# A change to a kernel

A Trainium2 kernel in raw Bass for eight cores. Each change is traced through the code before it is run; then its result is given, and at the end why.

## The inputs

From the reference program:

~~~python
D_MODEL = 1024
BATCH = 1
SEQ = 512
DEPTH = 1
CHUNK = 64
D_MIX = D_MODEL
D_SSM = D_MIX // 2
SSM_GROUP = 16
N_SSM_GROUPS = D_SSM // SSM_GROUP
SSM_STATE = 64
D_CONV = D_MIX - D_SSM
CONV_WIDTH = 31
D_IN_PROJ = D_SSM + 2 * D_CONV
PEER_HEADS = 8
PEER_KEYS = 128
PEER_EXPERTS = PEER_KEYS * PEER_KEYS
PEER_TOPK = 16
PEER_DKEY = 256
PEER_HALF = PEER_DKEY // 2
PEER_BLOCK = 128
EPS = 1e-6
DT_MIN = 0.001
DT_MAX = 0.1
kernel_name = "hybrid_s5_conformer_peer_block"
~~~

The reference program's inputs, by name, type and shape, before any split over the cores:

~~~text
x: float32 [1, 512, 1024]
norm1_g: float32 [1, 1024]
w_in: float32 [1, 1024, 1536]
lam_re: float32 [1, 32, 64]
lam_im: float32 [1, 32, 64]
log_dt: float32 [1, 32]
ssm_b_re: float32 [1, 32, 64, 16]
ssm_b_im: float32 [1, 32, 64, 16]
ssm_c_re: float32 [1, 32, 16, 64]
ssm_c_im: float32 [1, 32, 16, 64]
ssm_d: float32 [1, 512]
glu_w: float32 [1, 32, 16, 16]
glu_b: float32 [1, 512]
conv_w: float32 [1, 31, 512]
conv_b: float32 [1, 512]
conv_ln_g: float32 [1, 512]
conv_ln_b: float32 [1, 512]
w_out: float32 [1, 1024, 1024]
norm2_g: float32 [1, 1024]
peer_wq: float32 [1, 1024, 2048]
peer_k1: float32 [1, 128, 128]
peer_k2: float32 [1, 128, 128]
peer_u: float32 [1, 16384, 1024]
peer_v: float32 [1, 16384, 1024]
final_g: float32 [1024]
~~~

## The kernel

This version passes the check below. Parts that the changes do not touch are left out, as marked.

~~~python
from contextlib import ExitStack
import numpy as np
import concourse.bass as bass
from concourse import mybir
F32 = mybir.dt.float32
F32R = mybir.dt.float32r
U32 = mybir.dt.uint32
ALU = mybir.AluOpType
ACT = mybir.ActivationFunctionType
AX_X = mybir.AxisListType.X
CORES = 8
P = 128
D = 1024
T = 512
OWN = T // CORES
NC = D // P
BANK = 512
GROUPS, CH, STATE = 32, 16, 64
PAIRS = GROUPS // 2
D_SSM = GROUPS * CH
SUB = P // CH
NSUB = T // SUB
OWN_SUB = OWN // SUB
# ... lines 24 to 27 left out
HALF_SUB = SUB // 2
D_CONV = D - D_SSM
CT = D_CONV // P
WIDTH = 31
XC = 96
C0 = XC - OWN - (WIDTH - 1)
HEADS, KEYS, TOPK = 8, 128, 16
HP = HEADS // 2
EXPERTS = KEYS * KEYS
EPS = 1e-6
NEG = -3.0e38
U_SLOTS, V_SLOTS = 10, 11
BATCH = 4
V_LAG = BATCH + 1
ROUTE_AFTER = 1
# ... lines 43 to 49 stand in the diff
V_D = V_CW + CT * WIDTH
NV = V_D + CT
S_LR, S_LI, S_DT, S_BR, S_BI = (PAIRS * i for i in (0, 1, 2, 3, 3 + CH))
NS = S_BI + PAIRS * CH
PW = 2 * CH
QUADS = P // PW
TWO_PI = (6.28125, 0.0019350051879882812, 3.019916050e-07)
# ... lines 57 to 64 left out
REG_C = 21600
DVE_PARTS = 4
# ... lines 67 to 73 left out
    def step(self, ins):
        ins.then_inc(self.sem, 1)
        self.n += 1
        self.eng.wait_ge(self.sem, self.n)
# ... lines 78 to 83 left out
def build(nc, vecs, ssm, wdiag_d, cblk_d, bt_d, xw_d, xc_d, xr_d, winu_d, winc_d, wout_d, wq_d, bd_d, keys_d, g2_d, gf_d, u_tab, v_tab,
          out_d):
    with ExitStack() as ctx:
        def sb(name, shape, dt=F32):
            return ctx.enter_context(nc.sbuf_tensor(name, shape, dt))
        def sem(name):
            return ctx.enter_context(nc.semaphore(name))
        def sems(text):
            return map(sem, text.split())
# ... lines 93 to 99 stand in the diff
        keyT = sb("keyT", [P, 2, KEYS])
        bd = sb("bd", [P, CT, P])
        xr = sb("xr", [P, D])
        xn = sb("xn", [P, D])
        hc = sb("hc", [P, CT, XC])
        cv = sb("cv", [P, CT, OWN])
        cv_sq = sb("cv_sq", [P, CT, OWN])
        ln_std = sb("ln_std", [P, OWN])
        rstd = sb("rstd", [P, T // P])
        rstd_c = sb("rstd_c", [P, 1])
        ss2 = sb("ss2", [P, 4])
        x2T = sb("x2T", [P, NC, OWN])
        q_sb = sb("q_sb", [P, 4 * P])
        qT = sb("qT", [P, 2, P])
        dots = sb("dots", [P, HP, TOPK])
        gact = sb("gact", [P, HP, TOPK])
        gates = sb("gates", [P, HP, TOPK])
        eid = sb("eid", [P, HP, TOPK], U32)
        gstat = sb("gstat", [P, HP, 4])
# ... lines 119 to 142 stand in the diff
        own_s = [reg_b[:, i * 1024:(i + 1) * 1024].rearrange("p (a t) -> p a t", a=PAIRS) for i in range(4)]
        u_blk = own_s[3].rearrange("p (a q) t -> p a q t", q=QUADS)
        rot_a, rot_b = reg_b[:, 6656:7168], reg_b[:, 7168:7680]
        decay = reg_b[:, 6656:7680].rearrange("p (a t) -> p a t", a=PAIRS)
        wout = reg_b.rearrange("p (k n) -> p k n", k=NC)
        g2b, gfb, junk = (reg_b[:, i * 1024:(i + 1) * 1024] for i in range(3))
        v_lhs = reg_b[:, 3072:4096].rearrange("p (s k t) -> p s k t", s=LHS_SLOTS, k=BATCH)
# ... lines 150 to 158 left out
        topi = sb("topi", [P, 2, TOPK], U32)
        seli = sb("seli", [P, TOPK], U32)
        pos_u = sb("pos_u", [P, 2, TOPK], U32)
        TAB = PAIRS * (SUB + 1)
        with nc.sbuf_tensor("parts_c", [P, REG_C], F32R) as parts_c:
            pass
        reg_c = sb("reg_c", [P, REG_C])
# ... lines 166 to 177 left out
        rev_r, rev_i = (cut(PAIRS * SUB).rearrange("p (a k) -> p a k", a=PAIRS) for _ in range(2))
        small = cut(14 * PAIRS).rearrange("p (i a) -> p i a", i=14)
        m1_flat = cut(2 * PAIRS * P)
        m1 = m1_flat.rearrange("p (r a m) -> p r a m", r=2, a=PAIRS)
        ab_flat = cut(2 * PAIRS * P)
        ab_r, ab_i = (ab_flat[:, i * PAIRS * P:(i + 1) * PAIRS * P].rearrange("p (a j h) -> p a j h", a=PAIRS, j=SUB)
# ... lines 184 to 196 left out
        wdiag = reg_a[:, 8192:8192 + WIDTH * P].rearrange("p (k m) -> p k m", k=WIDTH)
        cprod = [reg_a[:, o:o + OWN * WIDTH].rearrange("p (t k) -> p t k", t=OWN) for o in (12288, 6144, 0)]
        wq = [reg[:, o:o + 4096].rearrange("p (k n) -> p k n", k=NC)
              for reg, o in ((reg_c, 0), (reg_a, 12288), (reg_a, 4096), (reg_a, 8192))]
        wq0_lo, wq0_hi = (parts_c[:, o:o + 4096].rearrange("p (k n) -> p k n", k=NC) for o in (0, 4096))
        x2_parts = parts_c[:, 8192:8192 + NC * P].rearrange("p (k e t) -> p k e t", k=NC, e=2)
        wc_hi, wc_lo = (parts_c[:, o:o + 4096].rearrange("p (a n) -> p a n", a=CT) for o in (9216, 13312))
        yc_hi, yc_lo = (parts_c[:, o:o + CT * P].rearrange("p (a e t) -> p a e t", a=CT, e=2) for o in (17408, 17920))
        uring = reg_c[:, 0:U_SLOTS * 1024].rearrange("p (s n) -> p s n", s=U_SLOTS)
        vring = reg_c[:, U_SLOTS * 1024:(U_SLOTS + V_SLOTS) * 1024].rearrange("p (s n) -> p s n", s=V_SLOTS)
        PS = ctx.enter_context(nc.psum_tensor("PS", [P, 8, BANK], F32))
        vec_in, prm_in, xc_in, misc_in, gb_in = sems("vec_in prm_in xc_in misc_in gb_in")
# ... lines 209 to 223 stand in the diff
        rev_done, abr_done, abi_done, turn_done, far_done, pw_done, ceff_done = sems(
            "rev_done abr_done abi_done turn_done far_done pw_done ceff_done")
        u_done, u_out, nat_out, uto_done, uto_out, own_in_done, bu_done, v_read = sems(
            "u_done u_out nat_out uto_done uto_out own_in_done bu_done v_read")
        scan_done, own_done, m1_part, m1_out, ut_done, us_out, z_done, z_read, hom_done = sems(
            "scan_done own_done m1_part m1_out ut_done us_out z_done z_read hom_done")
        y_done, y_out, gate_done, gsig_done, ys_done = sems("y_done y_out gate_done gsig_done ys_done")
        xcs_done, xcsq_done, msc_done, stdc_done, rstdc_done, v_done, g_done, gs_done, h_done, ht_done, hc_done = sems(
            "xcs_done xcsq_done msc_done stdc_done rstdc_done v_done g_done gs_done h_done ht_done hc_done")
        own_used, cv_done, mean_done, cen_done, cvsq_done, var_done, lnstd_done, hn_done, yc_done = sems(
            "own_used cv_done mean_done cen_done cvsq_done var_done lnstd_done hn_done yc_done")
        wo_done, x2_done, ss2_done, std2_done, rstd2_done, x2t_done, x2t_out, xn_done = sems(
            "wo_done x2_done ss2_done std2_done rstd2_done x2t_done x2t_out xn_done")
        q_done, q_out, qt_done, qt_out, s_done, s_used, top_done, eid_done, negmax_done, exp_done = sems(
            "q_done q_out qt_done qt_out s_done s_used top_done eid_done negmax_done exp_done")
        dots_done, gelu_done, lhs_done, v_used, u_used, peer_done, fin_done, fss_done, fstd_done, y_ready = sems(
            "dots_done gelu_done lhs_done v_used u_used peer_done fin_done fss_done fstd_done y_ready")
        out_stored = sem("out_stored")
        cprod_done, cprod_act, fss_sum, fgain_done, fgain_pool, frstd_done, y_scaled = sems(
# ... lines 243 to 247 left out
        def taps_of(a):
            own = hc[:, a, C0:C0 + OWN]
            w = vec[:, V_CW + a * WIDTH:V_CW + (a + 1) * WIDTH].rearrange("p (o k) -> p o k", o=1)
            return (bass.AP(tensor=own.tensor, offset=own.offset, ap=[*own.ap, [1, WIDTH]]),
                    w.broadcast_to([P, OWN, WIDTH]))
        def outer(k, c0):
            n = k.shape[-1]
            return (k.rearrange("p a (k o) -> p a k o", o=1).broadcast_to([P, PAIRS, n, CH]),
                    prm[:, c0:c0 + PAIRS * CH].rearrange("p (a o h) -> p a o h", a=PAIRS, o=1).broadcast_to(
                        [P, PAIRS, n, CH]))
        def turn_on(tt, step, r, i, n, more, ta, tb):
            lo, hi = slice(1, more + 1), slice(n + 1, n + more + 1)
            wr, wi = (x[:, :, n:n + 1].broadcast_to([P, PAIRS, more]) for x in (r, i))
            ta, tb = (x.rearrange("p (a k) -> p a k", a=PAIRS) for x in (ta, tb))
            tt(r[:, :, hi], r[:, :, lo], wr, ALU.mult)
            tt(ta, i[:, :, lo], wi, ALU.mult)
            tt(i[:, :, hi], r[:, :, lo], wi, ALU.mult)
            step(tt(tb, i[:, :, lo], wr, ALU.mult))
            tt(r[:, :, hi], r[:, :, hi], ta, ALU.subtract)
            step(tt(i[:, :, hi], i[:, :, hi], tb, ALU.add))
        def turn_back(tt, step, half):
# ... lines 269 to 273 left out
            step(tt(re, re, im, ALU.subtract))
            tt(s_r, s_r, s, ALU.mult)
            step(tt(s_i, s_i, c, ALU.mult))
            return tt(s_r, s_r, s_i, ALU.add)
        @block.sync
        def _(sp):
            for k in range(NC):
                sp.dma_start(xw[:, k, :], xw_d[:, k, :]).then_inc(chunk_in[k], 16)
                if k == 0:
                    sp.dma_start(vec[:], vecs).then_inc(vec_in, 16)
                sp.dma_start(winu[:, k, :], winu_d[:, k, :]).then_inc(chunk_in[k] if k else w0_in, 16)
# ... lines 285 to 288 left out
            sp.dma_start(xc, xc_d).then_inc(xc_in, 16)
# ... lines 290 to 293 left out
            sp.wait_ge(u_done, 4)
# ... lines 295 to 316 left out
        def _(pool):
            pool.iota(tab["kk"], [[0, PAIRS], [1, SUB + 1]], base=0, channel_multiplier=0,
                      allow_small_or_imprecise_dtypes=True).then_inc(pool_chain, 1)
            for at, n, base, each in ((0, OWN, 1, 1), (OWN, RUN, 0, SUB), (OWN + RUN, RUNS, 0, SUB * RUN)):
                pool.iota(steps[:, at:at + n], [[each, n]], base=base, channel_multiplier=0,
                          allow_small_or_imprecise_dtypes=True).then_inc(pool_chain, 1)
            pool.memset(ident[:], 0.0).then_inc(pool_chain, 1)
# ... lines 324 to 329 stand in the diff
            pool.wait_ge(pool_chain, 6)
            pool.affine_select(out=ident[:], in_=ident[:], compare_op=ALU.not_equal, fill=1.0, base=0,
                               pattern=[[-1, P]], channel_multiplier=1).then_inc(const_ok, 1)
            pool.affine_select(out=pair_eye[:], in_=pair_eye[:], compare_op=ALU.not_equal, fill=1.0, base=0,
                               pattern=[[-1, OWN]], channel_multiplier=1).then_inc(pool_chain, 1)
            pool.wait_ge(pool_chain, 7)
            pool.affine_select(out=pair_eye[:], in_=pair_eye[:], compare_op=ALU.not_equal, fill=1.0, base=-OWN,
# ... lines 337 to 355 stand in the diff
                pool.memset(far[:, :, 0:1], one)
                ins = pool.tensor_copy(far[:, :, 1:2], turn[:, :, OWN:OWN + 1])
            step(ins)
            for n, more in ((1, 1), (2, 2), (4, RUNS - 1 - 4)):
                turn_on(tt, step, far_r, far_i, n, more, spare[:, 0:PAIRS * more], spare[:, 384:384 + PAIRS * more])
            pool.wait_ge(mag_done, 1)
            for near, far in ((near_r, far_r), (near_i, far_i)):
# ... lines 363 to 367 left out
            for half in range(2):
                pool.wait_ge(scan_done, half + 1)
                turn_back(tt, step, half).then_inc(own_done, 1)
            pool.wait_ge(hc_done, 1)
            for a in (3, 2):
                tt(cprod[a - 1], *taps_of(a), ALU.mult).then_inc(cprod_done, 1)
# ... lines 374 to 384 stand in the diff
            for kind, n in order:
                hp, k = divmod(n, TOPK)
                if kind == "u":
                    if k % 8 == 0:
                        pool.wait_ge(eid_done, n // 8 + 1)
                    s = n_u % U_SLOTS
# ... lines 391 to 402 left out
            pool.wait_ge(fin_done, 1)
            pool.wait_ge(gb_in, 32)
            tt(junk[0:OWN, 0:BANK], xr[0:OWN, 0:BANK], gfb[0:OWN, 0:BANK], ALU.mult).then_inc(fgain_pool, 1)
        @block.scalar
        def _(act):
            act.wait_ge(warm_zero, 1)
# ... lines 409 to 422 stand in the diff
            act.activation(small[:, 0, :], prm[:, S_DT:S_DT + PAIRS], ACT.Exp).then_inc(dt_done, 1)
            for k in range(1, 3):
                window_chunk(k)
            act.wait_ge(angle_done, 1)
            act.activation(tab["mag"], tab["exps"], ACT.Exp).then_inc(trig_done, 1)
            act.activation(tab["sin"], tab["red"], ACT.Sin).then_inc(trig_done, 1)
            act.activation(tab["sinh"], tab["half"], ACT.Sin).then_inc(trig_done, 1)
# ... lines 430 to 452 stand in the diff
            for j2 in range(2):
                act.activation(
                    uT.rearrange("p a (c j i) -> p j a c i", c=OWN_SUB, j=2)[:, j2],
                    PS[:, 4 + 2 * j2, :].rearrange("p (i a c) -> p a c i", i=HALF_SUB, a=CT)[:, :, 32 - OWN_SUB:32],
                    ACT.Copy).then_inc(uto_out, 1)
            def decay_table(n):
                act.wait_ge(m1_part, nth_table(n))
                act.activation(m1[:, n // 4, (n % 4) * 4:(n % 4) * 4 + 4, :].rearrange("p a m -> p (a m)"),
                               PS[:, 6 + n % 2, :], ACT.Copy).then_inc(m1_out, 1)
            def sub_inputs(n):
                act.wait_ge(ut_done, n + 1)
                for e in range(2):
                    for j2 in range(2):
                        src = PS[e * 64:(e + 1) * 64, 6 + n % 2, :].rearrange("p (a j c) -> p a j c", a=4, j=2)
                        dst = u_sub[j2 * 64:(j2 + 1) * 64].rearrange("p (a e) c -> p a e c", e=2)
                        act.activation(dst[:, 4 * n:4 * n + 4, e, 0:PAST], src[:, :, j2, 0:PAST], ACT.Copy
# ... lines 469 to 473 left out
            act.activation(g_sig, PS[0:XC, 5, :], ACT.Sigmoid, scale=rstd_c[0:XC]).then_inc(gs_done, 1)
            act.wait_ge(ht_done, 1)
            act.activation(hc[:].rearrange("p a t -> p (a t)"), PS[:, 7, 0:CT * XC], ACT.Copy).then_inc(hc_done, 1)
            act.wait_ge(hc_done, 1)
            for k in range(WIDTH):
                ins = act.activation(cprod[0][:, :, k], hc[:, 1, C0 + k:C0 + k + OWN], ACT.Copy,
                                     scale=vec[:, V_CW + WIDTH + k:V_CW + WIDTH + k + 1])
# ... lines 481 to 484 left out
            for a in range(CT):
                act.activation(y_sig[:, a, :], PS[:, 3, a * OWN:(a + 1) * OWN], ACT.Sigmoid,
                               bias=vec[:, V_GB + a:V_GB + a + 1]).then_inc(gsig_done, 1)
            act.activation(warm[:], epsc[:], ACT.Sqrt)
            def wq_parts(lo, hi):
                for k in range(lo, hi):
                    act.wait_ge(wq0_in[k // CT], 16)
                    act.activation(wq0_hi[:, k], wq[0][:, k], ACT.Copy).then_inc(hi_done, 1)
            act.wait_ge(wout_in[1], 16)
            for n in range(2 * CT):
                h, a = divmod(n, CT)
                half = slice(h * BANK, (h + 1) * BANK)
                act.activation(wc_hi[:, a, half], wout[:, CT + a, half], ACT.Copy).then_inc(hi_done, 1)
# ... lines 498 to 502 left out
            act.activation(ln_std[:], PS[:, 7, OWN:2 * OWN], ACT.Sqrt, bias=epsc[:]).then_inc(lnstd_done, 1)
            act.wait_ge(hn_done, 1)
            for a in range(CT):
                act.activation(yc[:, a], cv[:, a, :], ACT.Silu, bias=vec[:, V_LB + a:V_LB + a + 1],
                               scale=vec[:, V_LG + a:V_LG + a + 1]).then_inc(yc_done, 1)
            act.activation(warm[:], epsc[:], ACT.Sqrt)
# ... lines 509 to 513 left out
            act.activation(ss2[:, 1:2], ss2[:, 0:1], ACT.Sqrt, bias=epsc[:], scale=1.0 / D).then_inc(std2_done, 1)
            act.wait_ge(rstd2_done, 1)
            def query(hp):
                act.wait_ge(q_done, hp + 1)
                rows = slice(0, P if hp == 0 else OWN)
                act.activation(q_sb[rows], PS[rows, hp % 2, :], ACT.Copy, scale=ss2[rows, 2:3]).then_inc(q_out, 1)
                act.wait_ge(qt_done, hp + 1)
                act.activation(qT[:].rearrange("p i n -> p (i n)"), PS[:, 2, 0:2 * P], ACT.Copy).then_inc(qt_out, 1)
            def exps(hp):
                act.wait_ge(negmax_done, hp + 1)
                act.activation(gates[:, hp, :], selv[:, hp, :], ACT.Exp, bias=gstat[:, hp, 0:1]).then_inc(exp_done, 1)
# ... lines 525 to 528 left out
            for b in range(BATCHES):
                hp, i = divmod(b, PER_HP)
                act.wait_ge(dots_done, b + 1)
                part = slice(i * BATCH, (i + 1) * BATCH)
                act.activation(gact[:, hp, part], dots[:, hp, part], ACT.Gelu).then_inc(gelu_done, 1)
                if i == ROUTE_AFTER and hp + 1 < HP:
                    exps(hp + 1)
            act.activation(warm[:], epsc[:], ACT.Sqrt)
# ... lines 537 to 543 left out
            act.activation(ss2[0:OWN, 1:2], ss2[0:OWN, 2:3], ACT.Sqrt, bias=ss2[0:OWN, 3:4], scale=1.0 / D
                           ).then_inc(fstd_done, 1)
            act.wait_ge(frstd_done, 1)
            act.wait_ge(fgain_done, 1)
            act.activation(junk[0:OWN, BANK:D], junk[0:OWN, BANK:D], ACT.Copy, scale=ss2[0:OWN, 2:3]
                           ).then_inc(y_scaled, 1)
            act.wait_ge(y_scaled, 1)
# ... lines 551 to 580 stand in the diff
                for j in range(HALF_SUB):
                    for a in range(CT):
                        for j2 in range(2):
                            rows = slice(j2 * 64 + 32, j2 * 64 + 64)
                            mm = pe.transpose(PS[:, 4 + 2 * j2, (j * CT + a) * 32:(j * CT + a + 1) * 32],
                                              u_nat[rows, j, a * P:(a + 1) * P], ident[rows, rows])
                mm.then_inc(uto_done, 1)
            def own_states():
                pe.wait_ge(u_out, 4)
# ... lines 590 to 597 left out
            def transposes(i):
# ... lines 599 to 606 left out
                for a in range(4):
                    if a == 0 and kind == "table":
                        pe.wait_ge((abr_done, abi_done)[n // 4], 1)
                    if kind == "table":
                        src = (ab_r, ab_i)[n // 4][:, (n % 4) * 4 + a].rearrange("p j h -> p (j h)")
                    else:
                        src = u_sb[:, 2 * (4 * n + a):2 * (4 * n + a) + 2].rearrange("p g j h -> p (g j h)")
                    mm = pe.transpose(bank[:, a * P:(a + 1) * P], src, ident[:])
                mm.then_inc(m1_part if kind == "table" else ut_done, 1)
            def conv_product(half, k):
                if k == 0:
                    pe.wait_ge(winc_in[1 - half], 16)
                mm = pe.matmul(PS[0:XC, 4 + half, :], xc[:, k, :], winc[:, 1 - half, k, :],
# ... lines 620 to 622 left out
            def sub_states(half):
                pe.wait_ge(us_out, 8 * (half + 1))
                pe.wait_ge(v_read, 2)
                for ri in range(2):
                    for g in range(half * GROUPS // 2, (half + 1) * GROUPS // 2):
# ... lines 628 to 631 left out
            pe.wait_ge(xcs_done, 1)
# ... lines 633 to 637 left out
            pe.wait_ge(std_done, 1)
# ... lines 639 to 674 left out
            for a in range(CT):
                mm = pe.transpose(PS[:, 7, a * XC:(a + 1) * XC], h_sb[:, a * P:(a + 1) * P], ident[0:XC, 0:XC])
# ... lines 677 to 687 left out
            def taps(lo, hi):
                for k in range(lo, hi):
# ... lines 690 to 722 left out
            pe.wait_ge(wout_in[1], 16)
            def turn_x2(h):
                pe.wait_ge(x2_done, h + 1)
                for k in range(CT):
                    c = h * BANK + k * P
                    mm = pe.transpose(PS[:, 6 + h, k * OWN:(k + 1) * OWN], xr[0:OWN, c:c + P], ident[0:OWN, 0:OWN])
                mm.then_inc(x2t_done, 1)
# ... lines 730 to 736 stand in the diff
                    if h == 1 and a == 1:
                        turn_x2(0)
                mm.then_inc(wo_done, 1)
            def first_queries():
                for k in range(NC):
                    if k == TURN_AT:
                        turn_x2(1)
                    if k % CT == 0:
                        pe.wait_ge(x2t_out, k // CT + 1)
# ... lines 746 to 752 stand in the diff
                mm.then_inc(q_done, 1)
            def queries(hp):
                if hp == 0:
                    first_queries()
                    return
                pe.wait_ge(wq_in[hp], 16)
                if hp >= 2:
# ... lines 760 to 799 left out
        @block.vector
        def _(dve):
            ch = Chain(dve, dve_chain)
            step = ch.step
            tt, ts, stt = dve.tensor_tensor, dve.tensor_scalar, dve.scalar_tensor_tensor
            dt, lrdt, lidt, den, fr, fi, t1, t2, nr, t3, t4, zero, nfr, nfi = (small[:, i, :] for i in range(14))
            lr, li = prm[:, S_LR:S_LR + PAIRS], prm[:, S_LI:S_LI + PAIRS]
# ... lines 807 to 819 stand in the diff
            tt(lrdt, lr, dt, ALU.mult)
            step(tt(lidt, li, dt, ALU.mult))
            dve.sem_inc(exps_done, 1)
            tt(tab["exps"], per_k(lrdt), tab["kk"], ALU.mult)
            step(tt(tab["phi"], per_k(lidt), tab["kk"], ALU.mult))
            step(ts(tab["turns"], tab["phi"], 0.15915494309189535, MAGIC, ALU.mult, ALU.add))
            step(ts(tab["turns"], tab["turns"], -MAGIC, None, ALU.add))
            step(stt(tab["red"], tab["turns"], -TWO_PI[0], tab["phi"], ALU.mult, ALU.add))
            step(stt(tab["phi"], tab["turns"], -TWO_PI[1], tab["red"], ALU.mult, ALU.add))
# ... lines 829 to 836 stand in the diff
            tt(tab["pr"], tab["mag"], tab["cos"], ALU.mult)
            step(tt(tab["pi"], tab["mag"], tab["sin"], ALU.mult))
            a_i = tab["pi"][:, :, 1]
            ts(nr, tab["pr"][:, :, 1], -1.0, None, ALU.add)
            tt(t1, lr, lr, ALU.mult)
            step(tt(t2, li, li, ALU.mult))
            step(tt(den, t1, t2, ALU.add))
# ... lines 844 to 848 left out
            tt(fr, t1, t2, ALU.add)
            step(tt(fi, t3, t4, ALU.subtract))
            tt(fr, fr, den, ALU.mult)
            step(tt(fi, fi, den, ALU.mult))
            ts(nfr, fr, -1.0, None, ALU.mult)
            step(ts(nfi, fi, -1.0, None, ALU.mult))
            for j in range(SUB):
                dve.tensor_copy(rev_r[:, :, j], tab["pr"][:, :, SUB - 1 - j])
# ... lines 857 to 875 stand in the diff
            def per_m(x):
                return x.rearrange("p (a m) -> p a m", m=1).broadcast_to([P, PAIRS, PW])
            dve.wait_ge(cb_in, 32)
# ... lines 879 to 896 stand in the diff
            dve.wait_ge(uto_out, 2)
            for q in range(QUADS):
                rows = slice(q * PW, (q + 1) * PW)
                ins = dve.tensor_copy(u_blk[rows, :, q, :], uT[rows])
            ins.then_inc(own_in_done, 1)
            tt(u_skip, uT, vec[:, V_D:V_D + CT].rearrange("p (a o) -> p a o", o=1).broadcast_to([P, CT, OWN]), ALU.mult
               ).then_inc(own_in_done, 1)
            step(tt(t8, *outer(rev_i, S_BI), ALU.mult))
            tt(ab_r, ab_r, t8, ALU.subtract).then_inc(abr_done, 1)
            def by_bank(x):
                return x.rearrange("p (b q) t -> p b q t", q=QUADS)
            for half in range(2):
# ... lines 909 to 919 left out
                tt(d_r, d_r, r_r, ALU.add)
                step(tt(d_i, d_i, r_i, ALU.subtract))
                flat_d_r, flat_r_r, flat_d_i, flat_r_i, factors = (x[:, mine].rearrange("p a t -> p (a t)")
                                                                   for x in (*own_s, decay))
                dve.tensor_tensor_scan(flat_r_r, factors, flat_d_r, 0.0, ALU.mult, ALU.add)
                dve.tensor_tensor_scan(flat_r_i, factors, flat_d_i, 0.0, ALU.mult, ALU.add).then_inc(scan_done, 1)
            tt(c_eff[:, 1], c_in[:, 0], per_m(nfi), ALU.mult)
            step(tt(c_in[:, 1], c_in[:, 1], per_m(nfr), ALU.mult))
            step(tt(c_eff[:, 1], c_eff[:, 1], c_in[:, 1], ALU.add))
            dve.sem_inc(ceff_done, 1)
            def before_own(half):
# ... lines 931 to 935 left out
                n_r, n_i = (x[:, mine].rearrange("p a (o r) -> p a o r", o=1).broadcast_to([P, HALF, RUNS, RUN])
# ... lines 937 to 942 left out
                step(dve.tensor_reduce(s_run.rearrange("p i a q -> p (i a q)"),
                                       z_prod.rearrange("p i a (q r) -> p (i a q) r", r=RUN), AX_X, ALU.add))
                tt(s_run[:, 0], s_run[:, 0], s_run[:, 1], ALU.subtract)
                step(tt(s_run[:, 2], s_run[:, 2], s_run[:, 3], ALU.add))
# ... lines 947 to 949 left out
                step(dve.tensor_reduce(s_red, s_far, AX_X, ALU.add))
                tt(s_0[:, 0, mine], s_red[:, 0], s_red[:, 1], ALU.subtract)
                step(tt(s_0[:, 1, mine], s_red[:, 2], s_red[:, 3], ALU.add))
                st_r, st_i = (s_0[:, i, mine].rearrange("p (a m) -> p a m", m=1).broadcast_to([P, HALF, PW])
# ... lines 954 to 961 left out
                tt(c_in[:, 0, mine], c_in[:, 0, mine], t_r, ALU.add)
                tt(c_in[:, 1, mine], c_in[:, 1, mine], t_i, ALU.subtract).then_inc(hom_done, 1)
# ... lines 964 to 967 left out
            stt(h_sb, PS[0:XC, 4, :], rstd_c[0:XC], g_sig, ALU.mult, ALU.mult).then_inc(h_done, 1)
# ... lines 969 to 972 left out
            step(dve.tensor_reduce(cv[:, 1, :], cprod[0], AX_X, ALU.add))
            dve.wait_ge(cprod_done, 1)
            step(dve.tensor_reduce(cv[:, 3, :], cprod[2], AX_X, ALU.add))
# ... lines 976 to 981 left out
            step(dve.tensor_reduce(cv[:, 2, :], cprod[1], AX_X, ALU.add))
            dve.wait_ge(dconv_done, 1)
            def bias(lo, hi):
                return vec[:, V_CB + lo:V_CB + hi].rearrange("p (a o) -> p a o", o=1).broadcast_to([P, hi - lo, OWN])
            tt(cv[:, 0:1], PS[:, 7, 0:OWN].rearrange("p (a t) -> p a t", a=1), bias(0, 1), ALU.add)
            tt(cv[:, 1:CT], cv[:, 1:CT], bias(1, CT), ALU.add).then_inc(cv_done, 1)
            def per_a(x):
# ... lines 989 to 995 stand in the diff
            wq_rests(0, DVE_PARTS)
            dve.wait_ge(lnstd_done, 1)
            step(dve.reciprocal(ln_std[:], ln_std[:]))
            dve.wait_ge(cvsq_done, 1)
            dve.wait_ge(cen_done, 1)
            tt(cv[:], cv[:], per_a(ln_std[:]), ALU.mult).then_inc(hn_done, 1)
            for a in range(CT):
                dve.wait_ge(yc_done, a + 1)
                twice = yc[:, a].rearrange("p (o t) -> p o t", o=1).broadcast_to([P, 2, OWN])
                step(dve.tensor_copy(yc_hi[:, a], twice))
                tt(yc_lo[:, a], twice, yc_hi[:, a].bitcast(F32), ALU.subtract).then_inc(yc_cut, 1)
            def x2t_half(h):
                gains = vec[:, V_G2 + h * CT:V_G2 + (h + 1) * CT].rearrange("p (k o) -> p k o", o=1)
                return (PS[:, 6 + h, 0:CT * OWN].rearrange("p (k t) -> p k t", k=CT),
                        gains.broadcast_to([P, CT, OWN]))
            dve.wait_ge(misc_in, 48)
            for h in range(2):
                half = slice(h * BANK, (h + 1) * BANK)
                dve.wait_ge(wo_done, h + 1)
                tt(xr[:, half], PS[:, 4 + h, :], xr[:, half], ALU.add).then_inc(x2_done, 1)
# ... lines 1016 to 1019 left out
                for k in range(CT):
                    ins = stt(x2_parts[:, h * CT + k, 1], x2t_ps[:, k], vec[:, V_G2 + h * CT + k:V_G2 + h * CT + k + 1],
                              x2_parts[:, h * CT + k, 0].bitcast(F32), ALU.mult, ALU.subtract)
# ... lines 1023 to 1034 left out
            def top8(n, values, index, src, cut):
                part = slice(8 * n, 8 * n + 8)
                rows = range(len(src))
                for j in rows:
                    ins = dve.max(values[j][:, part], src[j])
                stage(ins)
                for j in rows:
                    ins = dve.max_index(index[j][:, part], values[j][:, part], src[j])
                    if n == 0:
                        ins = dve.match_replace(cut[j], values[j][:, part], src[j], NEG)
                stage(ins)
            def experts(hp, n):
                part = slice(8 * n, 8 * n + 8)
                ts(pos_u[:, 0, part], seli[:, part], 4, None, ALU.logical_shift_right)
                stage(ts(pos_u[:, 1, part], seli[:, part], TOPK - 1, None, ALU.bitwise_and))
                stage(dve.tensor_copy(pos_f[:, :, part], pos_u[:, :, part]))
                eq8 = eq[:, :, part]
                stage(tt(eq8, pos_f[:, :, part].rearrange("p i (k o) -> p i k o", o=1).broadcast_to([P, 2, 8, TOPK]),
                         iota16[:].rearrange("p (a b j) -> p a b j", a=1, b=1).broadcast_to([P, 2, 8, TOPK]),
                         ALU.is_equal))
                stage(tt(eq8, eq8, topf.rearrange("p i (o j) -> p i o j", o=1).broadcast_to([P, 2, 8, TOPK]),
                         ALU.mult))
                stage(dve.tensor_reduce(e12[:, :, part], eq8, AX_X, ALU.add))
                stt(eid[:, hp, part], e12[:, 0, part], float(KEYS), e12[:, 1, part], ALU.mult, ALU.add
                    ).then_inc(eid_done, 1)
            def route(hp):
# ... lines 1061 to 1068 left out
                stage(tt(cand.rearrange("p (i j) -> p i j", i=TOPK),
                         topv[:, 0].rearrange("p (i j) -> p i j", j=1).broadcast_to([P, TOPK, TOPK]),
                         topv[:, 1].rearrange("p (i j) -> p i j", i=1).broadcast_to([P, TOPK, TOPK]), ALU.add))
                top8(0, [selv[:, hp]], [seli[:]], [cand], [cand_cut])
                experts(hp, 0)
                ts(gstat[:, hp, 0:1], selv[:, hp, 0:1], -1.0, None, ALU.mult)
# ... lines 1075 to 1078 left out
            def dot(hp, k):
# ... lines 1080 to 1082 left out
                ins = stt(uring[:, s, :], uring[:, s, :], 1.0, xn[:], ALU.mult, ALU.mult, accum_out=dots[:, hp, k:k + 1])
                ins.then_inc(u_used, 1)
                n_u += 1
            def normalise(hp):
                dve.wait_ge(exp_done, hp + 1)
                step(dve.tensor_reduce(gstat[:, hp, 1:2], gates[:, hp, :], AX_X, ALU.add))
                step(dve.reciprocal(gstat[:, hp, 2:3], gstat[:, hp, 1:2]))
            def weights(b):
                hp, i = divmod(b, PER_HP)
                part = slice(i * BATCH, (i + 1) * BATCH)
                dve.wait_ge(gelu_done, b + 1)
                step(stt(gates[:, hp, part], gates[:, hp, part], gstat[:, hp, 2:3], gact[:, hp, part], ALU.mult,
# ... lines 1095 to 1097 left out
                tt(v_lhs[:, b % LHS_SLOTS], pair_eye[:].rearrange("p (o t) -> p o t", o=1).broadcast_to([P, BATCH, OWN]),
                   gates[:, hp, part].rearrange("p (k o) -> p k o", o=1).broadcast_to([P, BATCH, OWN]), ALU.mult
# ... lines 1100 to 1103 left out
            stt(xn[:], xr[:], ss2[:, 2:3], g2b, ALU.mult, ALU.mult).then_inc(xn_done, 1)
# ... lines 1105 to 1116 left out
            for h in range(2):
                half = slice(h * BANK, (h + 1) * BANK)
                dve.wait_ge(peer_done, h + 1)
                tt(xr[0:OWN, half], PS[0:OWN, 4 + h, :], xr[0:OWN, half], ALU.add).then_inc(fin_done, 1)
            second = slice(BANK, D)
# ... lines 1122 to 1124 left out
            ts(ss2[0:OWN, 3:4], ss2[0:OWN, 0:1], 1.0 / D, EPS, ALU.mult, ALU.add).then_inc(fss_sum, 1)
# ... lines 1126 to 1129 left out
            ts(junk[0:OWN, 0:BANK], junk[0:OWN, 0:BANK], ss2[0:OWN, 2:3], None, ALU.mult).then_inc(y_ready, 1)
def kernel(**inputs):
# ... lines 1132 to 1135 left out
    def channels(v):
        return v.reshape(-1, P).T
# ... lines 1138 to 1152 left out
    taps[range(P), :, range(P)] = layer["conv_w"].T[:P]
    cw = layer["conv_w"].T.reshape(CT, P, WIDTH).transpose(1, 0, 2).reshape(P, -1)
# ... lines 1155 to 1157 left out
    log_dt = np.broadcast_to(layer["log_dt"][:, None], (GROUPS, STATE))
# ... lines 1159 to 1165 left out
    keys = np.stack([layer["peer_k1"].T, layer["peer_k2"].T], axis=1)
    shared = {
# ... lines 1168 to 1170 left out
        "winu": chunks(layer["w_in"][:, :D_SSM]),
# ... lines 1172 to 1175 left out
        "g2": np.broadcast_to(layer["norm2_g"], (P, D)), "gf": np.broadcast_to(a["final_g"], (P, D)),
# ... lines 1177 to 1179 left out
    padded = np.concatenate([np.zeros((T - OWN, D), np.float32), x])
    sub_order = [*range(PAST - 1, -1, -1), *range(PAST, NSUB)]
    in_maps = []
    for c in range(CORES):
        window = padded[c * OWN:c * OWN + T]
        own = {
            "xw": window.reshape(NSUB, 2, HALF_SUB, NC, P)[sub_order].transpose(4, 3, 2, 1, 0).reshape(P, NC, T),
            "xc": window[T - XC:].reshape(XC, NC, P).transpose(2, 1, 0),
            "xr": np.concatenate([window[T - OWN:]] * 2),
# ... lines 1189 to 1193 left out
    out = nc.dram_tensor("out", (OWN, D), F32, kind="ExternalOutput").ap()
    build(nc, args["vecs"], args["ssm"], args["wdiag"], args["cblk"], args["bt"], args["xw"], args["xc"], args["xr"],
          args["winu"], args["winc"], args["wout"], args["wq"], args["bd"], args["keys"], args["g2"], args["gf"], args["u_tab"], args["v_tab"], out)
    result = run_bass_kernel_spmd(nc, in_maps, core_ids=list(range(CORES)))
    return np.concatenate([r["out"] for r in result.results])[None]
~~~

## The check

Each version is built for the chip and then run in the instruction-level simulator with its race detector on. The run must end, and the outputs must be finite and agree with the reference within bounds. A version can fail by a data race, a semaphore race, a deadlock, NaN or inf, wrong values, a read of memory that it has not written, or a refusal by the build. The simulator fills memory that was never written with NaN and refuses most reads of bytes that still belong to an earlier tile.

## Change 1, to the kernel above

~~~diff
--- before.py
+++ after.py
@@ -43,7 +43,6 @@
 BATCHES = HP * TOPK // BATCH
 PER_HP = TOPK // BATCH
 LHS_SLOTS = 4
-RING = 4
 HALF = PAIRS // 2
 V_G1, V_G2, V_LG, V_LB, V_CB, V_GB = 0, 8, 16, 20, 24, 28
 V_CW = 32
@@ -93,7 +92,8 @@
         vec = sb("vec", [P, NV])
         ident = sb("ident", [P, P])
         mean_w = sb("mean_w", [P, P])
-        ones = sb("ones", [P, 1])
+        ones = sb("ones", [P, 32])
+        nth = sb("nth", [P, 1])
         epsc = sb("epsc", [P, 1])
         iota16 = sb("iota16", [P, TOPK])
         pair_eye = sb("pair_eye", [P, OWN])
@@ -119,24 +119,21 @@
         warm = sb("warm", [P, 1])
         steps = sb("steps", [P, N_MAGS])
         yc = sb("yc", [P, CT, OWN])
-        with nc.sbuf_tensor("parts", [P, 4 * 4096], F32R) as parts:
-            pass
         reg_a = sb("reg_a", [P, 4 * 4096])
         xw = reg_a[:, 0:4096].rearrange("p (k t) -> p k t", k=NC)
         winu = reg_a[:, 4096:8192].rearrange("p (k n) -> p k n", k=NC)
         winc = reg_a[:, 8192:16384].rearrange("p (h k n) -> p h k n", h=2, k=NC)
-        ring = parts[:, 12288:16384].rearrange("p (s i n) -> p s i n", s=RING, i=2)
-        x_lo, w_lo = (parts[:, o:o + 4096].rearrange("p (k n) -> p k n", k=NC) for o in (0, 4096))
+        xg = reg_a[:, 12288:16384].rearrange("p (k t) -> p k t", k=NC)
         u_sb = reg_a[:, 0:2048].rearrange("p (g j h) -> p g j h", g=GROUPS, j=4)
         u_sub = reg_a[:, 2048:4096].rearrange("p (g c) -> p g c", g=GROUPS)
         u_nat = reg_a[:, 4096:6144].rearrange("p (j n) -> p j n", j=4)
+        sq_part = reg_a[:, 4096:4096 + T]
         z_prod = reg_a[:, 4096:4096 + 4 * HALF * PAST].rearrange("p (i a c) -> p i a c", i=4, a=HALF)
         yT = reg_a[:, 2048:2304].rearrange("p (a t) -> p a t", a=CT)
         y_sig = reg_a[:, 2304:2560].rearrange("p (a t) -> p a t", a=CT)
         ys2 = reg_a[:, 2560:3072].rearrange("p (a e t) -> p a e t", a=CT, e=2)
         reg_b = sb("reg_b", [P, 8192])
         sq = reg_b[:, 0:4096].rearrange("p (k t) -> p k t", k=NC)
-        sq_sum = sq[:, 0, :]
         xc = reg_b[:, 4096:4864].rearrange("p (k t) -> p k t", k=NC)
         xc_sq = reg_b[:, 4864:5632].rearrange("p (k t) -> p k t", k=NC)
         g_sig, h_sb = reg_b[0:XC, 5632:6144], reg_b[0:XC, 6144:6656]
@@ -209,15 +206,15 @@
         chunk_in = [sem(f"chunk_in{k}") for k in range(NC)]
         w0_in = sem("w0_in")
         yc_cut, wq_lo_done, x2t_whole = sems("yc_cut wq_lo_done x2t_whole")
-        hi_done, x_lo_done, w_lo_done, chunk_used = sems("hi_done x_lo_done w_lo_done chunk_used")
+        xg_done, hi_done, w_lo_done = sems("xg_done hi_done w_lo_done")
         winc_in = [sem(f"winc_in{k}") for k in range(2)]
         wout_in = [sem(f"wout_in{k}") for k in range(2)]
         wq0_in = [sem(f"wq0_in{k}") for k in range(2)]
         wq_in = [sem(f"wq_in{k}") for k in range(HP)]
         const_ok, dve_chain, pool_chain, pool_tables = sems(
             "const_ok dve_chain pool_chain pool_tables")
-        sq_done, sq_added, ms_done, std_done, rstd_done = sems(
-            "sq_done sq_added ms_done std_done rstd_done")
+        sq_done, sq_added, sq_out, ms_done, std_done, rstd_done = sems(
+            "sq_done sq_added sq_out ms_done std_done rstd_done")
         cb_in, warm_zero, wdiag_in, dconv_done = sems("cb_in warm_zero wdiag_in dconv_done")
         dt_done, exps_done, angle_done, trig_done, mag_done = sems(
             "dt_done exps_done angle_done trig_done mag_done")
@@ -324,6 +321,7 @@
             pool.memset(pair_eye[:], 0.0).then_inc(pool_chain, 1)
             pool.memset(ones[:], 1.0).then_inc(const_ok, 1)
             pool.memset(epsc[:], EPS).then_inc(const_ok, 1)
+            pool.memset(nth[:], 1.0 / 32).then_inc(const_ok, 1)
             pool.memset(mean_w[:], 1.0 / D_CONV).then_inc(const_ok, 1)
             pool.iota(iota16[:], [[1, TOPK]], base=0, channel_multiplier=0,
                       allow_small_or_imprecise_dtypes=True).then_inc(const_ok, 1)
@@ -337,19 +335,6 @@
                                pattern=[[-1, OWN]], channel_multiplier=1).then_inc(const_ok, 1)
             chain = Chain(pool, pool_tables)
             step, tt = chain.step, pool.tensor_tensor
-            for k in range(NC):
-                pool.wait_ge(hi_done, 2 * k + 2)
-                pool.tensor_tensor(w_lo[:, k], winu[:, k, :], ring[:, k % RING, 1].bitcast(F32), ALU.subtract
-                                   ).then_inc(w_lo_done, 1)
-            pool.wait_ge(sq_done, NC)
-            for n in (4, 2):
-                step(tt(sq[:, 0:n, :], sq[:, 0:n, :], sq[:, n:2 * n, :], ALU.add))
-            tt(sq_sum, sq_sum, sq[:, 1, :], ALU.add).then_inc(sq_added, 1)
-            t8 = m1_flat[:, PAIRS * P:].rearrange("p (a k h) -> p a k h", a=PAIRS, k=SUB)
-            pool.wait_ge(rev_done, 1)
-            tt(ab_i, *outer(rev_r, S_BI), ALU.mult)
-            step(tt(t8, *outer(rev_i, S_BR), ALU.mult))
-            tt(ab_i, ab_i, t8, ALU.add).then_inc(abi_done, 1)
             pool.wait_ge(turn_done, 1)
             for near, far, turn, one in ((near_r, far_r, turn_r, 1.0), (near_i, far_i, turn_i, 0.0)):
                 pool.tensor_copy(near, turn[:, :, 0:OWN:SUB])
@@ -374,11 +359,11 @@
             for n in range(2 * CT):
                 h, a = divmod(n, CT)
                 half = slice(h * BANK, (h + 1) * BANK)
-                pool.wait_ge(hi_done, 2 * NC + n + 1)
+                pool.wait_ge(hi_done, n + 1)
                 tt(wc_lo[:, a, half], wout[:, CT + a, half], wc_hi[:, a, half].bitcast(F32), ALU.subtract
                    ).then_inc(w_lo_done, 1)
             for k in range(DVE_PARTS, NC):
-                pool.wait_ge(hi_done, 2 * NC + 2 * CT + k + 1)
+                pool.wait_ge(hi_done, 2 * CT + k + 1)
                 tt(wq0_lo[:, k], wq[0][:, k], wq0_hi[:, k].bitcast(F32), ALU.subtract).then_inc(w_lo_done, 1)
             n_u = n_v = 0
             pool.wait_ge(y_done, 1)
@@ -409,14 +394,9 @@
             act.activation(warm[:], warm[:], ACT.Exp)
             act.wait_ge(vec_in, 16)
             def window_chunk(k):
-                if k >= RING:
-                    act.wait_ge(chunk_used, k - RING + 1)
                 act.wait_ge(chunk_in[k], 32 if k else 16)
-                act.activation(ring[:, k % RING, 0], xw[:, k, :], ACT.Copy, scale=vec[:, V_G1 + k:V_G1 + k + 1]
-                               ).then_inc(hi_done, 1)
-                if k == 0:
-                    act.wait_ge(w0_in, 16)
-                act.activation(ring[:, k % RING, 1], winu[:, k, :], ACT.Copy).then_inc(hi_done, 1)
+                act.activation(xg[:, k, :], xw[:, k, :], ACT.Copy, scale=vec[:, V_G1 + k:V_G1 + k + 1]
+                               ).then_inc(xg_done, 1)
                 act.activation(sq[:, k, :], xw[:, k, :], ACT.Square).then_inc(sq_done, 1)
             window_chunk(0)
             act.wait_ge(prm_in, 16)
@@ -430,23 +410,26 @@
             for k in range(3, NC):
                 window_chunk(k)
             act.wait_ge(exps_done, 1)
+            act.wait_ge(pool_chain, 4)
             for a in range(PAIRS):
                 ins = act.activation(mags[:, a, :], steps[:], ACT.Exp, scale=small[:, 1, a:a + 1])
             ins.then_inc(mag_done, 1)
             act.wait_ge(xc_in, 16)
             act.activation(xc_sq, xc, ACT.Square).then_inc(xcsq_done, 1)
-            act.wait_ge(const_ok, 6)
+            act.wait_ge(const_ok, 7)
             act.activation(warm[:], epsc[:], ACT.Sqrt)
+            act.wait_ge(sq_added, 2)
+            act.activation(sq_part, PS[:, 7, :], ACT.Copy).then_inc(sq_out, 1)
             act.wait_ge(ms_done, 1)
-            act.activation(rstd[:], PS[:, 7, 0:T // P], ACT.Sqrt, bias=epsc[:], scale=1.0 / D).then_inc(std_done, 1)
+            act.activation(rstd[:], PS[:, 6, 8:8 + T // P], ACT.Sqrt, bias=epsc[:], scale=1.0 / D).then_inc(std_done, 1)
             act.wait_ge(msc_done, 1)
             act.activation(rstd_c[0:XC], PS[0:XC, 6, 0:1], ACT.Sqrt, bias=epsc[0:XC], scale=1.0 / D
                            ).then_inc(stdc_done, 1)
             act.wait_ge(rstd_done, 1)
             act.wait_ge(u_done, 4)
-            for j in range(2):
+            for j in range(T // P):
                 act.activation(u_nat[:, j, :], PS[:, j, :], ACT.Copy, scale=rstd[:, j:j + 1]).then_inc(nat_out, 1)
-            for j in range(2):
+            for j in range(T // P):
                 act.activation(u_sb[:, :, j, :], PS[:, j, :].rearrange("p (g h) -> p g h", g=GROUPS), ACT.Copy,
                                scale=rstd[:, j:j + 1]).then_inc(u_out, 1)
             act.wait_ge(uto_done, 1)
@@ -551,30 +534,36 @@
             act.dma_start(out_d[:, BANK:D], junk[0:OWN, BANK:D]).then_inc(out_stored, 16)
         @block.tensor
         def _(pe):
+            def square_sums(half):
+                pe.wait_ge(const_ok, 7)
+                for q in range(4):
+                    k = half * 4 + q
+                    pe.wait_ge(sq_done, k + 1)
+                    mm = pe.matmul(PS[q * 32:(q + 1) * 32, 7, :], ones[:], sq[:, k, :], start=(half == 0),
+                                   stop=(half == 1))
+                mm.then_inc(sq_added, 1)
             for k in range(NC):
-                hi = ring[:, k % RING]
-                pe.wait_ge(hi_done, 2 * k + 2)
-                for part in range(3):
-                    if part == 1:
-                        pe.wait_ge(x_lo_done, k + 1)
-                    if part == 2:
-                        pe.wait_ge(w_lo_done, k + 1)
-                    for j in range(4):
-                        mm = pe.matmul(PS[:, j, :], (x_lo[:, k] if part == 1 else hi[:, 0])[:, j * P:(j + 1) * P],
-                                       w_lo[:, k] if part == 2 else hi[:, 1], start=(k == 0 and part == 0),
-                                       stop=(k == NC - 1 and part == 2))
-                        if k == NC - 1 and part == 2:
-                            mm.then_inc(u_done, 1)
-                if k < NC - RING:
-                    mm.then_inc(chunk_used, 1)
-            pe.wait_ge(const_ok, 6)
-            pe.wait_ge(sq_added, 1)
+                pe.wait_ge(xg_done, k + 1)
+                if k == 0:
+                    pe.wait_ge(w0_in, 16)
+                else:
+                    pe.wait_ge(chunk_in[k], 32)
+                if k == 5:
+                    square_sums(0)
+                if k == NC - 1:
+                    square_sums(1)
+                for j in range(4):
+                    mm = pe.matmul(PS[:, j, :], xg[:, k, j * P:(j + 1) * P], winu[:, k, :], start=(k == 0),
+                                   stop=(k == NC - 1))
+                    if k == NC - 1:
+                        mm.then_inc(u_done, 1)
+            pe.wait_ge(sq_out, 1)
             for j in range(T // P):
-                mm = pe.matmul(PS[:, 7, j:j + 1], sq_sum[:, j * P:(j + 1) * P], ones[:], start=True, stop=True)
+                mm = pe.matmul(PS[:, 6, 8 + j:9 + j], sq_part[:, j * P:(j + 1) * P], nth[:], start=True, stop=True)
             mm.then_inc(ms_done, 1)
             pe.wait_ge(xcsq_done, 1)
             for k in range(NC):
-                mm = pe.matmul(PS[0:XC, 6, 0:1], xc_sq[:, k, :], ones[:], start=(k == 0), stop=(k == NC - 1))
+                mm = pe.matmul(PS[0:XC, 6, 0:1], xc_sq[:, k, :], ones[:, 0:1], start=(k == 0), stop=(k == NC - 1))
             mm.then_inc(msc_done, 1)
             def own_inputs():
                 pe.wait_ge(nat_out, 4)
@@ -730,7 +719,7 @@
             for h in range(2):
                 for a in range(CT):
                     pe.wait_ge(yc_cut, a + 1)
-                    pe.wait_ge(w_lo_done, NC + h * CT + a + 1)
+                    pe.wait_ge(w_lo_done, h * CT + a + 1)
                     project(h, wc_hi[:, a], yc_hi[:, a])
                     project(h, wc_hi[:, a], yc_lo[:, a])
                     mm = project(h, wc_lo[:, a], yc_hi[:, a], stop=(a == CT - 1))
@@ -746,7 +735,7 @@
                     if k < DVE_PARTS:
                         pe.wait_ge(wq_lo_done, k + 1)
                     else:
-                        pe.wait_ge(w_lo_done, NC + 2 * CT + k - DVE_PARTS + 1)
+                        pe.wait_ge(w_lo_done, 2 * CT + k - DVE_PARTS + 1)
                     for n, w in enumerate((wq0_hi, wq0_lo)):
                         mm = pe.matmul(PS[:, 0, :], x2_parts[:, k].rearrange("p e t -> p (e t)"), w[:, k],
                                        start=(k == 0 and n == 0), stop=(k == NC - 1 and n == 1))
@@ -807,13 +796,6 @@
             def per_k(x):
                 return x.rearrange("p (a k) -> p a k", k=1).broadcast_to([P, PAIRS, SUB + 1])
             dve.memset(warm[:], 0.0).then_inc(warm_zero, 1)
-            def window_rest(k):
-                dve.wait_ge(vec_in, 16)
-                dve.wait_ge(hi_done, 2 * k + 1)
-                dve.wait_ge(sq_done, k + 1)
-                stt(x_lo[:, k], xw[:, k, :], vec[:, V_G1 + k:V_G1 + k + 1], ring[:, k % RING, 0].bitcast(F32),
-                    ALU.mult, ALU.subtract).then_inc(x_lo_done, 1)
-            window_rest(0)
             dve.wait_ge(prm_in, 16)
             dve.wait_ge(dt_done, 1)
             dve.wait_ge(pool_chain, 1)
@@ -829,8 +811,6 @@
             step(stt(tab["red"], tab["turns"], -TWO_PI[2], tab["phi"], ALU.mult, ALU.add))
             step(ts(tab["red"], tab["red"], PI_IN, -PI_IN, ALU.min, ALU.max))
             ts(tab["half"], tab["red"], 0.5, None, ALU.mult).then_inc(angle_done, 1)
-            for k in (1, 2):
-                window_rest(k)
             dve.wait_ge(trig_done, 3)
             step(tt(tab["cos"], tab["sinh"], tab["sinh"], ALU.mult))
             step(ts(tab["cos"], tab["cos"], -2.0, 1.0, ALU.mult, ALU.add))
@@ -857,19 +837,15 @@
                 ins = dve.tensor_copy(rev_i[:, :, j], tab["pi"][:, :, SUB - 1 - j])
             step(ins)
             dve.sem_inc(rev_done, 1)
-            for k in (3, 4):
-                window_rest(k)
+            dve.wait_ge(xcsq_done, 1)
+            dve.wait_ge(vec_in, 16)
+            tt(xc, xc, vec[:, V_G1:V_G1 + NC].rearrange("p (k o) -> p k o", o=1).broadcast_to([P, NC, XC]), ALU.mult
+               ).then_inc(xcs_done, 1)
             dve.tensor_copy(turn_r[:, :, 0:SUB + 1], tab["cos"])
             step(dve.tensor_copy(turn_i[:, :, 0:SUB + 1], tab["sin"]))
             for n in (8, 16, 32):
-                if n > 8:
-                    window_rest(5 if n == 16 else 6)
                 turn_on(tt, step, turn_r, turn_i, n, n, rot_a[:, 0:PAIRS * n], rot_b[:, 0:PAIRS * n])
             dve.sem_inc(turn_done, 1)
-            window_rest(7)
-            dve.wait_ge(xcsq_done, 1)
-            tt(xc, xc, vec[:, V_G1:V_G1 + NC].rearrange("p (k o) -> p k o", o=1).broadcast_to([P, NC, XC]), ALU.mult
-               ).then_inc(xcs_done, 1)
             step(dve.memset(zero, 0.0))
             step(dve.tensor_copy(decay, tab["mag"][:, :, 1:2].broadcast_to([P, PAIRS, OWN])))
             step(dve.tensor_copy(decay[:, :, 0], zero))
@@ -879,18 +855,15 @@
             tt(c_eff[:, 0], c_in[:, 0], per_m(fr), ALU.mult)
             step(tt(c_eff[:, 1], c_in[:, 1], per_m(fi), ALU.mult))
             step(tt(c_eff[:, 0], c_eff[:, 0], c_eff[:, 1], ALU.subtract))
+            t8 = m1_flat[:, PAIRS * P:].rearrange("p (a k h) -> p a k h", a=PAIRS, k=SUB)
+            tt(ab_i, *outer(rev_r, S_BI), ALU.mult)
+            step(tt(t8, *outer(rev_i, S_BR), ALU.mult))
+            tt(ab_i, ab_i, t8, ALU.add).then_inc(abi_done, 1)
             dve.wait_ge(std_done, 1)
             dve.reciprocal(rstd[:], rstd[:]).then_inc(rstd_done, 1)
-            dve.wait_ge(rstd_done, 1)
-            dve.wait_ge(u_done, 4)
-            for j in range(2, 4):
-                ts(u_nat[:, j, :], PS[:, j, :], rstd[:, j:j + 1], None, ALU.mult).then_inc(nat_out, 1)
-            for j in range(2, 4):
-                ts(u_sb[:, :, j, :], PS[:, j, :].rearrange("p (g h) -> p g h", g=GROUPS), rstd[:, j:j + 1], None, ALU.mult
-                   ).then_inc(u_out, 1)
             dve.wait_ge(stdc_done, 1)
             dve.reciprocal(rstd_c[0:XC], rstd_c[0:XC]).then_inc(rstdc_done, 1)
-            dve.wait_ge(sq_added, 1)
+            dve.wait_ge(sq_added, 2)
             step(dve.memset(u_blk, 0.0))
             t8 = m1_flat[:, 0:PAIRS * P].rearrange("p (a k h) -> p a k h", a=PAIRS, k=SUB)
             tt(ab_r, *outer(rev_r, S_BR), ALU.mult)
@@ -989,7 +962,7 @@
                 return x.rearrange("p (o t) -> p o t", o=1).broadcast_to([P, CT, OWN])
             def wq_rests(lo, hi):
                 for k in range(lo, hi):
-                    dve.wait_ge(hi_done, 2 * NC + 2 * CT + k + 1)
+                    dve.wait_ge(hi_done, 2 * CT + k + 1)
                     tt(wq0_lo[:, k], wq[0][:, k], wq0_hi[:, k].bitcast(F32), ALU.subtract).then_inc(wq_lo_done, 1)
             dve.wait_ge(mean_done, 1)
             tt(cv[:], cv[:], per_a(PS[:, 7, 0:OWN]), ALU.subtract).then_inc(cen_done, 1)
~~~

### Trace

1. The diff, hunk by hunk.
- `RING` goes; `ones` becomes [P, 32]; `nth` [P, 1] is new.
- `parts`, `ring`, `x_lo`, `w_lo` and `sq_sum` go; `xg` (reg_a 12288:16384) and `sq_part` (reg_a 4096:4608) come.
- Semaphores: `x_lo_done` and `chunk_used` go; `xg_done` and `sq_out` come.
- Pool: `nth` memset on `const_ok`; `w_lo`, square-adding and `ab_i` work removed; `hi_done` targets drop by 2*NC.
- ACT: `window_chunk` writes `xg`; waits `pool_chain` 4, `const_ok` 7, `sq_added` 2; bank 7 copied to `sq_part`; `rstd` reads bank 6, columns 8:12; ACT evacuates all four `u_nat` and `u_sb` rows.
- PE: `square_sums` in bank 7, one fp32 matmul per chunk and j, `ms` in bank 6; `w_lo_done` targets drop by NC.
- DVE: `window_rest` and evacuations go; `xcs` moves earlier; `ab_i` arrives; `sq_added` target is 2.

2. Constants. `const_ok` gets ones, epsc, nth, mean_w, iota16, the ident select and the last pair_eye select: 7, matching `act.wait_ge(const_ok, 7)` and PE's wait. Pool reaches them without waiting for another engine. `pool_chain` starts with kk, three `steps` iotas, two memsets: 4 covers `steps`, replacing the order formerly gained through the ring. All printed waits are consistent.

3. Is `xg` safe against `winc`? `xg` holds eight separate 512-column slots, so no slot is reused: k=0 at 12288, k=4 at 14336, k=7 at 15872. It occupies exactly the old ring's bytes, which overlap winc half 1. The load waits for `winc` are left out; the printed `sp.wait_ge(u_done, 4)` is one candidate. Nothing printed shows an early load, so no fault can be drawn here.

4. PE input loop. At k=0 it waits `xg_done` 1 and `w0_in`; at k=4 `xg_done` 5 and `chunk_in[4]` 32; at k=7 `square_sums(1)`, needing `sq_done` 8. ACT reaches chunk 7 after `angle_done`, which DVE gives after `dt_done`, itself issued after chunk 0. No cycle. The last k increments `u_done` four times.

5. Square sums. Half 0 writes k=0..3 to partitions 0:32, 32:64, 64:96 and 96:128 of bank 7, M=32, N=512, `start` true. The zero region is bank times quadrant, so each start clears only its own. Half 1 adds k=4..7 to the same quadrants with start false. Each row then holds the sum for k and k+4, repeated 32 times; the product with `nth`=1/32 over 128 rows gives the whole sum. Different column tiles may share a bank, as the Trainium skill's PSUM page states. All 128x512 words are written before `act.activation(sq_part, PS[:, 7, :], ...)`. Values are right.

6. Does `sq_part` overwrite live `winu`? Bytes 4096:4608 are chunk 0 of winu. Its matmuls precede `square_sums(1)` on PE, and the TensorE page says MATMULs complete in program order, so `sq_added` 2 covers them. `u_nat[:, 0]` overwrites `sq_part` only after ACT waits `rstd_done`, which follows `std_done` and `ms_done`, hence PE's read. Closed.

7. Bank 6. PE runs
`mm = pe.matmul(PS[:, 6, 8 + j:9 + j], sq_part..., nth[:], start=True, stop=True)`, four times, then `mm.then_inc(ms_done, 1)`, then `pe.wait_ge(xcsq_done, 1)`, then eight matmuls into `PS[0:XC, 6, 0:1]`.
Numerically the groups are harmless: each `ms` group is one matmul, and the later start at column 0 clears bits, not the data in 8:12.

8. Can the ACT read overlap those eight matmuls? ACT does `act.wait_ge(ms_done, 1)` and then `act.activation(rstd[:], PS[:, 6, 8:8 + T // P], ACT.Sqrt, ...)`, partitions 0:128. PE's only wait between the two groups is `xcsq_done`. ACT issues `xc_sq` before the `sq_part` copy, and PE has already waited for `sq_out`, so `xcsq_done` has normally been 1 for some time. PE therefore continues into bank 6, quadrants 0 to 2, exactly when `ms_done` releases ACT to read them. `std_done` is the increment that would order them; PE's printed `pe.wait_ge(std_done, 1)` comes later, after `pe.wait_ge(xcs_done, 1)` in the later top-level code.
In the old code `ms` was in bank 7, `msc` in bank 6, so this read and these writes never met. Disjoint columns do not help: the PSUM page says a TensorE write and a ScalarE read in one bank and quadrant collide whatever the columns, with wrong data read. Not closed.

9. Other banks. The `sq_part` read of bank 7 is before `sq_out`; PE issues no bank 7 write in the printed interval. The `rstd_c` read of bank 6 follows `msc_done`; `own_inputs` then waits `nat_out` 4, which ACT gives after that read. The `u` products in banks 0 to 3 are read by ACT alone; `own_states` waits `u_out` 4.

10. DVE moves. `xcs` waits `xcsq_done` and `vec_in`; ACT's path to `xcsq_done` needs `exps_done` and `angle_done`, both earlier on DVE. `ab_i` uses upper `m1_flat` as t8, freed by `abi_done` before tables 4 and up; `ab_r` uses the lower half as before, with t8 redefined. The `u_blk` memset covers reg_b 3072:4096, thus `sq[:, 6:8]`; `sq_added` 2 shows PE has finished with them. Sound.

11. Later counts. `hi_done` is now 1..8 for `wc_hi`, then 9..16 for `wq0_hi`; Pool waits n+1 and 2*CT+k+1. PE's `w_lo_done` waits run 1..8, then 9..12 for k=4..7, equal to Pool's 8+4 increments. The SBUF growth is 128 bytes; the total cannot be formed from the printed lines.

12. Weighing. Arithmetic, counts and aliasing hold in the printed code. One unordered pair remains: ACT's read of `PS[:, 6, 8:12]` against PE's `msc` writes in the same bank, and the likely timing puts them together. The doubt is whether the detector counts a bank rather than bytes. The likeliest failure is a PSUM bank conflict, met before any wrong value is compared.

Verdict before the run: it fails with a data race (chance of passing: 36 in 100).

### Result

The version failed with a data race.

~~~text
PsumBankConflict: PSUM bank conflict (core 0): Activation READ(PS) and the earlier PE WRITE(PS) both use PSUM bank 6, partitions 0-31, and nothing orders them: the earlier instruction is PE instruction #52 and engine Activation is only synchronized with PE instructions through #44.
Prior Instruction I-1061 :  PE Matmult out=[dt.float32@PS_set+3072:[[4096, 96], [1, 1]]] in=[dt.float32@ones_set:[[32, 128], [1, 1]], dt.float32@reg_b_set+5536:[[8192, 128], [1, 96]]] start_tensor_calc=False stop_tensor_calc=True tile_size=(128, 128) tile_position=(0, 0)  update:S[msc_done]++1
Current Instruction I-773 : ACT Activation wait:S[ms_done]>=1 out=[dt.float32@rstd_set:[[4, 128], [1, 4]]] in=[dt.float32@PS_set+3080:[[4096, 128], [1, 4]], dt.float32@epsc_set:[[1, 128], [1, 1]], 0.0009765625, 0] func=ActivationFunctionType.Sqrt  update:S[std_done]++1
~~~

## Trying a fix

Step 8 found this fault. PE #52 is the last of eight xc_sq matmuls (#45 to #52) in bank 6; Activation, released by ms_done, knows PE only through #44 and reads columns 8 to 11. PE must wait for std_done before the first of the eight.

~~~diff
--- before.py
+++ after.py
@@ -562,4 +562,5 @@
                 mm = pe.matmul(PS[:, 6, 8 + j:9 + j], sq_part[:, j * P:(j + 1) * P], nth[:], start=True, stop=True)
             mm.then_inc(ms_done, 1)
+            pe.wait_ge(std_done, 1)
             pe.wait_ge(xcsq_done, 1)
             for k in range(NC):
~~~

The Sqrt that reads bank 6 now completes before any xc_sq matmul writes there. Activation needs only ms_done to give std_done, and PE has already issued that, so no cycle forms. No count or space changes, and the later std_done wait stays satisfied. The remaining risk is a second conflict hidden behind this one, likely in a left-out line that relied on the removed waits or on the DVE evacuations. Chance of passing: 81 in 100.

The patched version passed the check.

The run confirms that with `pe.wait_ge(std_done, 1)` ahead of the eight matmuls the check finds no conflict or deadlock; the patched version was not run on a chip. The wait cures the fault and adds no count or space. It gives up the overlap of the `msc` matmuls with ACT's read. Returning the `ms` result to bank 7 is another place, but its next PE writes are likely in left-out lines.

## Why change 1 failed

The PSUM page of the Trainium skill gives the rule, and the detector applies the same one: guard by bank and quadrant, even for disjoint columns. Before the change, `PS[:, 7, 0:T // P]` kept the read in a different bank from `msc`. A chip would be harmed if the accesses overlap, since that page measures `PSUM_COLLISION` and wrong data. Overlap here is likely.

The trace in hindsight. The trace's verdict was right. Step 8 decided it: `std_done` would order the pair, and PE waited for it only after writing bank 6. Step 6 misnames its unit, since 4096:4608 are fp32 elements of `reg_a`, not bytes. Recounted: `const_ok` 7, `hi_done` 8 + 8, `w_lo_done` 8 + 4, growth 31*4 + 4 = 128 bytes, and quadrants 0 to 2 for 96 partitions all hold. The result settles step 12's doubt: the detector goes by bank and partitions, although columns 0 and 8 to 11 differ. Step 3 rested on left-out `winc` waits, and step 9 partly on left-out PE calls; the patched version keeps those lines, so its pass finds no fault there in the simulator. Of step 8's "normally been 1 for some time", the 1 is certain, because ACT's queue is in order and PE has waited for `sq_out`; only the length of time is a guess, which the verdict does not need.

To carry over. When a matmul result moves to another PSUM bank, list the next writes that PE issues into that bank and quadrant and find the wait that holds them behind the ScalarE or VectorE read; separate columns do not order or protect them.
